# A change to a kernel

A Trainium2 kernel in raw Bass. Each change is traced through the code before it is run; then its result is given, and at the end why.

## The inputs

From the reference program:

~~~python
D_MODEL = 1024
BATCH = 1
SEQ = 512
DEPTH = 4
N_MIXERS = 3
N_A_LAYERS = (DEPTH + 2) // 3
N_B_LAYERS = (DEPTH + 1) // 3
N_C_LAYERS = DEPTH // 3
HEAD_DIM = 64
EPS = 1e-6
A_GROUPS = ((128, 1), (512, 4), (2048, 16))
A_N_GROUPS = len(A_GROUPS)
A_HEADS = 8
A_BLOCK = 128
A_IN = 3 * A_N_GROUPS * A_HEADS * HEAD_DIM
A_OUT = A_HEADS * HEAD_DIM
B_HEADS = 16
B_KV_HEADS = 4
B_IDX_HEADS = 8
B_IDX_DIM = 64
B_TOPK_MAX = 256
B_BLOCK = 128
B_SPLITS = (B_HEADS * HEAD_DIM, B_KV_HEADS * HEAD_DIM, B_KV_HEADS * HEAD_DIM,
            B_IDX_HEADS * B_IDX_DIM, B_IDX_DIM, B_IDX_HEADS)
B_IN = sum(B_SPLITS)
B_OUT = B_HEADS * HEAD_DIM
C_HEADS = 8
C_KDIM = 128
C_VDIM = 128
C_CONV = 4
C_CHUNK = 64
C_CONV_CH = 2 * C_HEADS * C_KDIM + C_HEADS * C_VDIM
C_SPLITS = (C_CONV_CH, C_HEADS * C_VDIM, C_HEADS, C_HEADS)
C_IN = sum(C_SPLITS)
C_OUT = C_HEADS * C_VDIM
D_FF = 4 * D_MODEL
NUM_BUCKETS = 32
MAX_DISTANCE = 2048
A_BIAS_COLS = A_N_GROUPS * A_HEADS
def setup_inputs(seed: int = 0) -> dict:
    key = jax.random.key(seed)
    ks = jax.random.split(key, 21)
    def nrm(k, shape, scale):
        return jax.random.normal(k, shape, jnp.float32) * scale
    def gain(k, shape):
        return 1.0 + 0.05 * jax.random.normal(k, shape, jnp.float32)
    dt = jnp.exp(jax.random.uniform(ks[20], (N_C_LAYERS, C_HEADS), jnp.float32, math.log(1e-3), math.log(1e-1)))
    return {
        'x': nrm(ks[0], (BATCH, SEQ, D_MODEL), 1.0),
        'rel_bias': nrm(ks[1], (NUM_BUCKETS, N_BIAS_COLS), 0.5),
        'norm_mix': gain(ks[2], (DEPTH, D_MODEL)),
        'norm_mlp': gain(ks[3], (DEPTH, D_MODEL)),
        'mlp_w1': nrm(ks[4], (DEPTH, D_MODEL, D_FF), D_MODEL ** -0.5),
        'mlp_w2': nrm(ks[5], (DEPTH, D_FF, D_MODEL), D_FF ** -0.5),
        'a_w_in': nrm(ks[6], (N_A_LAYERS, D_MODEL, A_IN), D_MODEL ** -0.5),
        'a_q_gain': gain(ks[7], (N_A_LAYERS, HEAD_DIM)),
        'a_k_gain': gain(ks[8], (N_A_LAYERS, HEAD_DIM)),
        'a_w_out': nrm(ks[9], (N_A_LAYERS, A_OUT, D_MODEL), A_OUT ** -0.5),
        'b_w_in': nrm(ks[10], (N_B_LAYERS, D_MODEL, B_IN), D_MODEL ** -0.5),
        'b_q_gain': gain(ks[11], (N_B_LAYERS, HEAD_DIM)),
        'b_k_gain': gain(ks[12], (N_B_LAYERS, HEAD_DIM)),
        'b_w_out': nrm(ks[13], (N_B_LAYERS, B_OUT, D_MODEL), B_OUT ** -0.5),
        'c_w_in': nrm(ks[14], (N_C_LAYERS, D_MODEL, C_IN), D_MODEL ** -0.5),
        'c_conv_w': nrm(ks[15], (N_C_LAYERS, C_CONV, C_CONV_CH), C_CONV ** -0.5),
        'c_a_log': jnp.log(jax.random.uniform(ks[16], (N_C_LAYERS, C_HEADS), jnp.float32, 1.0, 16.0)),
        'c_dt_bias': jnp.log(jnp.expm1(dt)),
        'c_o_gain': gain(ks[17], (N_C_LAYERS, C_VDIM)),
        'c_w_out': nrm(ks[18], (N_C_LAYERS, C_OUT, D_MODEL), C_OUT ** -0.5),
    }
def setup_inputs(seed=0):
    import zlib
    import numpy as np
    out = dict(_drawn_inputs(seed))
    spreads = {}
    factors = {'a_q_gain': 4.203, 'a_k_gain': 4.045, 'b_q_gain': 8.0, 'b_k_gain': 8.0, 'c_o_gain': 3.905}
    for name, (base, spread) in spreads.items():
        noise = np.random.default_rng([zlib.crc32(name.encode()), seed]).standard_normal(out[name].shape)
        drawn = base * np.exp(spread * noise) if base else spread * noise
        out[name] = __import__('jax').numpy.asarray(drawn.astype(out[name].dtype))
    for name, factor in factors.items():
        out[name] = (out[name] * factor).astype(out[name].dtype)
    return out
~~~

## The kernel

This version passes the check below. Parts that the changes do not touch are left out, as marked.

~~~python
import math
from contextlib import ExitStack
import concourse.bass as bass
import numpy as np
from concourse import mybir
F32 = mybir.dt.float32
F32R = mybir.dt.float32r
ALU = mybir.AluOpType
ACT = mybir.ActivationFunctionType
AX = mybir.AxisListType
P = 128
TOK = 512
NB = TOK // P
# ... lines 14 to 25 left out
C_HEADS = 8
# ... lines 27 to 31 left out
A_NEAR, A_FAR, RW = RW_B, RW_B + 384, RW_B + 640
# ... lines 33 to 47 left out
G_BK = G_BQ + 1
G_CO = G_BK + 1
G_CONV = G_CO + 1
NPARAM = G_CONV + 4 * 3 * C_HEADS
M_ID, M_ONES, M_HALVES = 0, 1, 2
M_CAUSAL, M_DECAY, M_PAST, M_LEVEL = 3, 4, 5, 6
LEVELS = 7
NMASK = M_LEVEL + LEVELS
COMMON_MASKS = 4
KINDS = (0, 1, 2, 0)
def plan():
    chunks = []
# ... lines 60 to 77 left out
def trunk(nc, x_in, rel_bias, params, c_gates, masks, bucket_rows, bias_mask, mlp_w1, mlp_w2,
          a_w_in, a_w_out, b_w_in, b_w_out, c_w_in, c_w_out, out, layers=range(DEPTH)):
    CHUNKS = [c for c in plan() if c[1] in layers]
    N = len(CHUNKS)
    first_chunk, chunk_at, tile0 = {}, {}, [0]
# ... lines 83 to 86 left out
    raw_value, at = [], [0, 0]
# ... lines 88 to 93 left out
    with ExitStack() as ctx:
        def sb(name, shape, dt=F32):
            return ctx.enter_context(nc.sbuf_tensor(name, shape, dt))
        def sem(name):
            return ctx.enter_context(nc.semaphore(name))
        x = sb("x", [P, CT, TOK])
        h_hi, h_lo = sb("h_hi", [P, CT, TOK], F32R), sb("h_lo", [P, CT, TOK], F32R)
        g_hi, g_lo = sb("g_hi", [P, CT, TOK], F32R), sb("g_lo", [P, CT, TOK], F32R)
# ... lines 102 to 104 left out
        par = sb("par", [P, NPARAM])
        com = sb("com", [P, COMMON_MASKS, P])
        eps_col, eps2_col, eps2p_col = (sb(name, [P, 1]) for name in ("eps_col", "eps2_col", "eps2p_col"))
        ident, ones, halves, causal = (com[:, k, :] for k in range(COMMON_MASKS))
        sq = [sb(f"sq{k}", [P, TOK])[:] for k in range(2)]
        ss, rs, em = (sb(name, [P, TOK])[:] for name in ("ss", "rs", "em"))
# ... lines 111 to 114 left out
        def part(n):
            a = arena[:, taken[0]:taken[0] + n]
            taken[0] += n
            assert taken[0] <= ARENA, taken[0]
            return a
# ... lines 120 to 129 left out
        bank = [ctx.enter_context(nc.psum_tensor(f"bank{k}", [P, TOK], F32)) for k in range(8)]
        lin_bank = bank[0:2]
        stat_bank = bank[7]
        bias_dram = nc.dram_tensor("bias_scratch", [BIAS_COLS, RW], F32, kind="Internal").ap()
# ... lines 134 to 143 left out
        copied = sem("copied")
# ... lines 145 to 154 left out
        yh_done, yl_done = sem("yh_done"), sem("yl_done")
# ... lines 156 to 166 left out
        gate_step, gate_ln, gates_ready = sem("gate_step"), sem("gate_ln"), sem("gates_ready")
        gate_exp, cols_turned, cols_copied = sem("gate_exp"), sem("cols_turned"), sem("cols_copied")
        gates_summed, cmask_loaded, col_exp = sem("gates_summed"), sem("cmask_loaded"), sem("col_exp")
        conv_step, conv_done, tanh_done, silu_done = sem("conv_step"), sem("conv_done"), sem("tanh_done"), sem("silu_done")
        qsquared, k_turned, k_squared = sem("qsquared"), sem("k_turned"), sem("k_squared")
        k_summed, k_log, k_rms, k_cols = sem("k_summed"), sem("k_log"), sem("k_rms"), sem("k_cols")
        rows_spread, age_done = sem("rows_spread"), sem("age_done")
        decay_done, grow_done = sem("decay_done"), sem("grow_done")
        kk_done, kv_turned, kv_scaled = sem("kk_done"), sem("kv_turned"), sem("kv_scaled")
        level0_done, qkd_done = sem("level0_done"), sem("qkd_done")
        at_raw, at_done, atl_done = sem("at_raw"), sem("at_done"), sem("atl_done")
        u_done, t_turned, t_init, t_done = sem("u_done"), sem("t_turned"), sem("t_init"), sem("t_done")
        w_done, w_copied, tw_done = sem("w_done"), sem("w_copied"), sem("tw_done")
        wt_done, wt_copied = sem("wt_done"), sem("wt_copied")
# ... lines 181 to 187 stand in the diff
            at_y += {0: A_PAIRS, 1: B_PAIRS, 2: C_HEADS}[KINDS[i]]
        q_first, copy_first, at_q, at_c = {}, {}, 0, 0
# ... lines 190 to 248 left out
        def cols():
            return part(NB * C_HEADS).rearrange("p (c h) -> p c h", c=NB)
        gc_col, beta_col, e_last, k_decay, beta_g = (cols() for _ in range(5))
# ... lines 252 to 268 stand in the diff
        m_level = [cmask[:, 2 + k, :] for k in range(LEVELS)]
        gate_rows = Wm.rearrange("p c n -> p (c n)")[0:GATE_A + C_HEADS, :]
        gate_cols = bank[2][:, 0:NB * (GATE_A + C_HEADS)].rearrange("p (c n) -> p c n", c=NB)
# ... lines 272 to 289 left out
        def chunks(m):
            return m.rearrange("p (c n) -> p c n", c=NB)
        def bk4(k):
            return bank[k][:].rearrange("p (c n) -> p c n", c=NB)
        def halves_of(m, k, second):
            v = m.rearrange("p c (b z s) -> p c b z s", z=2, s=1 << k)
# ... lines 296 to 304 stand in the diff
            return f, z, B_ORDER[z]
        def b_masked(u):
            f, z, _ = b_unit(u)
# ... lines 308 to 314 left out
        def b_ended(i, s):
            lo, hi = b_fill(s)
# ... lines 317 to 337 left out
        def a_ended(i, G):
            lo, hi = a_share(G)
# ... lines 340 to 344 left out
        def by_class(m):
# ... lines 346 to 353 stand in the diff
            def load(n, dst, src):
                sp.dma_start(dst, src).then_inc(raw_loaded[n % 2], 16)
            def rows(w, c0, cols, kt=CT, r0=0):
                return w[r0:r0 + kt * P, c0:c0 + cols].rearrange("(k p) n -> p k n", p=P)
            def chunk(n):
                stage, i, k, kt, _ = CHUNKS[n]
# ... lines 360 to 373 left out
                elif stage == "bo":
                    z, c0 = k // 2, TOK * (k % 2)
                    for s in range(2):
                        r0 = (8 * z + 4 * s) * HD
                        src = b_w_out[0][r0:r0 + 4 * HD, c0:c0 + TOK].rearrange("(t p) n -> p t n", p=HD)
# ... lines 379 to 435 left out
        def _(pool):
# ... lines 437 to 446 left out
            def split_ahead(m):
                if m + 2 < N:
                    split(m + 2)
            def qk_scale(kind, Q, dst):
                pool.wait_ge(qrs_done, Q + 1)
                nc.gpsimd.tensor_tensor(dst, dst, mem[kind]["rs"], ALU.mult).then_inc(qk_ready, 1)
# ... lines 453 to 461 left out
                def part(G):
                    for k, n, t in a_ended(i, G - 1):
                        qk_scale(0, a_q(i, k, n, t), a_qk_tile(k, t - tile0[n]))
# ... lines 465 to 524 left out
            def mixer_c(i):
# ... lines 526 to 528 left out
                for h in range(C_HEADS):
                    pool.wait_ge(at_done, h + 1)
                    for k in range(1, LEVELS):
                        if k > 3:
# ... lines 533 to 540 stand in the diff
            nc.gpsimd.memset(eps2p_col[:], EPS * EPS * P).then_inc(scaled, 1)
# ... lines 542 to 561 left out
        def _(act):
# ... lines 563 to 570 left out
            def round_ahead(m):
                if m + 2 < N:
                    rounding(m + 2)
# ... lines 574 to 614 left out
            def mlp(li, i, m):
                n = first_chunk["mlp", i]
                T, G, X = tile0[n], 8 * QUARTERS * li, added(li, True)
# ... lines 618 to 697 left out
                def part(G):
                    for k, n, t in a_ended(i, G - 1):
                        qk_rms(0, a_q(i, k, n, t))
                    for x in a_ended(i, G):
                        ended(*x)
# ... lines 703 to 833 left out
            def c_tanh(i, items):
                for h, k in items:
                    n = tanh_index(h, k)
                    if n >= 2:
                        act.wait_ge(silu_done, n - 1)
                    if k < 3:
                        act.wait_ge(conv_done, 3 * h + k + 1)
# ... lines 841 to 847 stand in the diff
                t0 = tile0[n0]
                act.dma_start(cmask, masks[M_DECAY * P:, :].rearrange("(k p) n -> p k n", p=P)).then_inc(cmask_loaded, 16)
                act.dma_start(gate_in, c_gates[0:1, :].to_broadcast([P, 2 * C_HEADS])).then_inc(cmask_loaded, 16)
# ... lines 851 to 870 left out
                def key_squares(h):
                    act.wait_ge(k_turned, h + 1)
                    if h:
                        act.wait_ge(k_summed, h)
                    nc.scalar.activation(ksq, bk4(4), ACT.Square).then_inc(k_squared, 1)
                def key_scales(h):
                    act.wait_ge(k_summed, h + 1)
                    if h:
                        act.wait_ge(k_cols, h)
                    nc.scalar.activation(k_ln, k_sum, ACT.Ln, bias=eps_col[:]).then_inc(k_log, 1)
                    act.wait_ge(k_log, h + 1)
# ... lines 882 to 932 stand in the diff
            act.dma_start(bmask_sb[0:BIAS_COLS, :], bias_mask).then_inc(const_loaded, 16)
            act.preload_act_table_set("natural_log_exp_and_others")
            act.wait_ge(const_loaded, 80)
            nc.scalar.activation(par[:, G_AQ:G_AQ + 2], par[:, G_AQ:G_AQ + 2], ACT.Copy, scale=-HD ** -0.5).then_inc(scaled, 1)
            nc.scalar.activation(par[:, G_BQ:G_BQ + 1], par[:, G_BQ:G_BQ + 1], ACT.Copy, scale=-HD ** -0.5).then_inc(scaled, 1)
# ... lines 938 to 954 left out
        def _(dve):
# ... lines 956 to 988 left out
            def mlp(li, i, m):
                T, G, X = tile0[first_chunk["mlp", i]], 8 * QUARTERS * li, added(li, True)
# ... lines 991 to 1062 left out
                def low(f):
                    dve.wait_ge(yh_done, y_first[i] + f + 1)
                    nc.vector.tensor_tensor(g_lo[:, f, :], o_near[f % 2], g_hi[:, f, :].bitcast(F32),
                                            ALU.subtract).then_inc(yl_done, 1)
                def part(G):
                    for k, n, t in a_ended(i, G):
                        add_eps(0, a_q(i, k, n, t), ("query" if t == tile0[n] else "key", k % 3 > 0))
# ... lines 1070 to 1167 left out
                def low(f):
                    dve.wait_ge(yh_done, y_first[i] + f + 1)
                    nc.vector.tensor_tensor(g_lo[:, f, :], byf, g_hi[:, f, :].bitcast(F32), ALU.subtract).then_inc(yl_done, 1)
# ... lines 1171 to 1201 left out
            def c_copy(i, h, k):
                dve.wait_ge(lin_done, tile0[first_chunk["chd", i]] + 4 * h + k + 1)
                b = lin_bank[k % 2][:]
                if k < 3:
                    t = 3 * h + k
                    if t >= 2:
# ... lines 1208 to 1214 stand in the diff
                for s in steps:
                    w = par[:, G_CONV + (3 - s) * 3 * C_HEADS + k * C_HEADS + h:][:, 0:1]
                    if s == 0:
                        dve.wait_ge(copied, copy_first[i] + 2 + 4 * h + k + 1)
                        nc.vector.tensor_scalar(y, xt, w, None, ALU.mult).then_inc(conv_step, 1)
                    else:
                        dve.wait_ge(conv_step, 3 * t + s)
                        nc.vector.scalar_tensor_tensor(y[:, s:], xt[:, :TOK - s], w, y[:, s:], ALU.mult,
                                                       ALU.add).then_inc(conv_step if s < 3 else conv_done, 1)
# ... lines 1224 to 1230 stand in the diff
                def link(ins):
# ... lines 1232 to 1258 left out
            def mixer_c(li, i):
# ... lines 1260 to 1278 left out
                def key_sums(h):
                    dve.wait_ge(k_squared, h + 1)
                    nc.vector.tensor_reduce(k_sum, ksq, AX.X, ALU.add).then_inc(k_summed, 1)
                def key_cols(h):
                    dve.wait_ge(k_rms, h + 1)
                    nc.vector.scalar_tensor_tensor(gc_k, k_ln, 0.5, gc_col[:, :, h], ALU.mult, ALU.add)
                    nc.vector.tensor_tensor(beta_k, k_inv, beta_col[:, :, h], ALU.mult)
                    nc.vector.tensor_tensor(beta_gk, k_inv, beta_g[:, :, h], ALU.mult)
# ... lines 1287 to 1318 stand in the diff
                    dve.wait_ge(at_raw, h + 1)
                    nc.vector.tensor_tensor(at, at, bk4(3), ALU.mult).then_inc(at_done, 1)
                    dve.wait_ge(at_done, h + 1)
                    nc.vector.tensor_tensor(Um, at, m_level[0].unsqueeze(1).to_broadcast([P, NB, P]),
                                            ALU.mult).then_inc(level0_done, 1)
# ... lines 1324 to 1335 stand in the diff
                            a = halves_of(Tm, k, False)
# ... lines 1337 to 1374 stand in the diff
                ins = nc.vector.tensor_tensor(bias_rows[0:BIAS_COLS, a:z], bank[(2, 3, 6)[k]][0:BIAS_COLS, 0:z - a],
                                              bmask_sb[0:BIAS_COLS, a:z], ALU.add)
# ... lines 1377 to 1398 left out
        def _(pe):
# ... lines 1400 to 1443 left out
            def out_ahead(i, j, lo, hi):
                n0 = first_chunk["out", i]
                kt = CHUNKS[n0][3]
                assert hi <= 24 * (kt - 1) // kt
                product(n0, tile0[n0] + j, (g_hi, g_lo), kt, lo, hi, yl_done, y_first[i], None)
# ... lines 1449 to 1521 left out
            def mlp(li, i):
                n = first_chunk["mlp", i]
                G, X = 8 * QUARTERS * li, added(li, True)
# ... lines 1525 to 1566 left out
                def fill(G):
                    lo, hi = a_share(G)
                    for j, (k, n, t) in enumerate(a_tiles(i)):
                        a, b = max(lo, 24 * j), min(hi, 24 * j + 24)
                        if a < b:
                            tile(n, t, a - 24 * j, b - 24 * j)
                    for k, n, t in a_ended(i, G - 1):
                        sum_qk(0, a_q(i, k, n, t))
# ... lines 1575 to 1665 left out
            def mixer_b(li, i):
# ... lines 1667 to 1739 left out
                def fill(s):
                    lo, hi = b_fill(s)
                    for k in range(8):
                        a, z = max(lo, 12 * k), min(hi, 12 * k + 12)
                        if a < z:
                            n = chunk_at["bo", i, k // 4]
                            product(n, tile0[n] + k % 4, (g_hi, g_lo), 4, 2 * (a - 12 * k), 2 * (z - 12 * k), yl_done,
                                    y_first[i], "quad")
                    if s in (B_UNITS + 1, B_UNITS + 2):
                        n = chunk_at["bo", i, 2]
                        product(n, tile0[n] + s - B_UNITS - 1, (g_hi, g_lo), 4, 0, 18, yl_done, y_first[i], "quad")
# ... lines 1751 to 1763 left out
            def in_halves(out, lhsT, rhs, start, stop):
                for z in (0, HD):
                    mm = nc.tensor.matmul(out[z:z + HD], lhsT[:, z:z + HD], rhs, start=start, stop=stop)
                return mm
            def mixer_c(li, i):
                n0, n1 = first_chunk["cab", i], first_chunk["chd", i]
                product(n0, tile0[n0], H, CT, 0, 24, hl_done, 16 * li, None)
                norm(2 * li)
# ... lines 1772 to 1780 stand in the diff
                            if a < z:
                                product(n1 + 2 * h + k // 2, tile0[n1] + 4 * h + k, H, CT, a - 24 * k, z - 24 * k, None, 0, None)
                fill(0, 0, 12)
                pe.wait_ge(copied, copy_first[i] + 2)
# ... lines 1785 to 1788 left out
                fill(0, 12, 34)
                pe.wait_ge(gates_ready, 1)
# ... lines 1791 to 1839 stand in the diff
                        else:
                            pe.wait_ge(t_done, 5 * h + k - 1)
                        pe.wait_ge(atl_done, 6 * h + k)
# ... lines 1843 to 1849 stand in the diff
                            pe.wait_ge(qkd_done, h + 1)
# ... lines 1851 to 1854 left out
                        for c in range(NB):
# ... lines 1856 to 1899 stand in the diff
                mm = nc.tensor.matmul(bank[(2, 3, 6)[k]][0:BIAS_COLS, 0:z - a], rb_in[0:BUCKETS, :], bucket_sb[0:BUCKETS, a:z],
# ... lines 1901 to 1926 left out
    part = np.log(d / np.float32(exact)) / np.float32(math.log(2048 / exact)) * np.float32(BUCKETS - exact)
# ... lines 1928 to 1944 left out
    rows = np.zeros((BUCKETS, RW), np.float32)
    rows[t5_bucket(np.maximum(dist, 0)), np.arange(RW)] = np.where(dist >= 0, -1.0, 0.0)
# ... lines 1947 to 1982 left out
~~~

## The check

Each version is built for the chip and then run in the instruction-level simulator with its race detector on. The run must end, and the outputs must be finite and agree with the reference within bounds. A version can fail by a data race, a semaphore race, a deadlock, NaN or inf, wrong values, a read of memory that it has not written, or a refusal by the build. The simulator fills memory that was never written with NaN and refuses most reads of bytes that still belong to an earlier tile.

## Change 1, to the kernel above

~~~diff
--- before.py
+++ after.py
@@ -181,7 +181,7 @@
         vn_done, vn_copied, ds_done, state_done = sem("vn_done"), sem("vn_copied"), sem("ds_done"), sem("state_done")
         o_done, osq_done, osum_done, oln_done, ors_done = (sem("o_done"), sem("osq_done"), sem("osum_done"),
                                                            sem("oln_done"), sem("ors_done"))
-        on_done, y32_done = sem("on_done"), sem("y32_done")
+        on_done, y32_done, qsum_done = sem("on_done"), sem("y32_done"), sem("qsum_done")
         y_first, at_y = {}, 0
         for i in layers:
             y_first[i] = at_y
@@ -252,17 +252,17 @@
         gz, ge, gu, gl_, gd, gr = (cols() for _ in range(6))
         cx = [part(TOK) for _ in range(2)]
         cy = [[part(TOK) for _ in range(3)] for _ in range(2)]
-        cg = [part(TOK) for _ in range(2)]
+        cg = [part(TOK) for _ in range(3)]
         cth = [part(TOK) for _ in range(2)]
         csq, ors, on = sq, em, ss
         ksq = part(TOK).rearrange("p (c n) -> p c n", c=NB)
         k_sum, k_ln, k_inv, gc_k, beta_k, beta_gk, decay_k = (part(NB) for _ in range(7))
         def four():
             return part(TOK).rearrange("p (c n) -> p c n", c=NB)
-        qe, grow, decay, qkd, at = (four() for _ in range(5))
+        grow, decay, at = (four() for _ in range(3))
         atl = [four() for _ in range(3)]
-        Tm, Um, Wm = four(), four(), four()
-        v_beta, k_beta, k_dec, wt = four(), four(), four(), four()
+        Tm, Wm, k_beta, wt = four(), four(), four(), four()
+        Ums, qes, qkds, v_betas, k_decs = ([four(), four()] for _ in range(5))
         vn = [part(P) for _ in range(2)]
         state = part(P)
         m_decay, m_past = cmask[:, 0, :], cmask[:, 1, :]
@@ -296,9 +296,13 @@
             return v[:, :, :, 1 if second else 0, :]
         def packed(bank_k, k):
             return bank[bank_k][:, 0:NB * 64].rearrange("p (c b s) -> p c b s", c=NB, s=1 << k)
-        FILL = dict(rows=33, t=37, wt=79, vn=(83, 83, 83, 83), o=83, osum=96)
-        FILL_W = {k: 37 + 7 * k - 4 for k in range(1, LEVELS)}
-        FILL_TW = {k: 37 + 7 * k for k in range(1, LEVELS)}
+        LAST = C_HEADS - 1
+        def ds_bank(h):
+            return bank[1] if h < LAST - 1 else bank[4]
+        def wt_bank(h):
+            return 1 if h < LAST else 4
+        def sum_bank(h):
+            return bank[0] if h < LAST - 1 else bank[4] if h < LAST else bank[3]
         mem = {0: dict(sq=[asq], rs=ars), 1: dict(sq=bsq, rs=brs)}
         def b_unit(u):
             f, z = divmod(u, NB)
@@ -346,8 +350,8 @@
             return m.rearrange("p (j r) -> p r j", r=NB)
         def tanh_index(h, k):
             if k == 3:
-                return 4 * h + 3 + (3 if h + 1 < C_HEADS else 0)
-            return k if h == 0 else 4 * h - 1 + k
+                return min(4 * h + 9, 24 + h)
+            return k + (3 * h if h < 2 else 4 * h - 2)
         block = ctx.enter_context(nc.Block())
         @block.sync
         def _(sp):
@@ -533,8 +537,9 @@
                             pool.wait_ge(w_done, 6 * h + k - 3)
                         nc.gpsimd.tensor_tensor(atl[k % 3], at, m_level[k].unsqueeze(1).to_broadcast([P, NB, P]),
                                                 ALU.mult).then_inc(atl_done, 1)
+                        if k == 3 and h + 1 < C_HEADS:
+                            split_ahead(n0 + 3 + 2 * h)
                     if h + 1 < C_HEADS:
-                        split_ahead(n0 + 3 + 2 * h)
                         split_ahead(n0 + 4 + 2 * h)
             nc.gpsimd.memset(eps_col[:], EPS).then_inc(scaled, 1)
             nc.gpsimd.memset(eps2_col[:], EPS * EPS).then_inc(scaled, 1)
@@ -841,7 +846,7 @@
                         src = cy[h % 2][k]
                     else:
                         act.wait_ge(copied, copy_first[i] + 2 + 4 * h + 4)
-                        src = cg[h % 2]
+                        src = cg[h % 3]
                     nc.scalar.activation(cth[n % 2], src, ACT.Tanh).then_inc(tanh_done, 1)
             def mixer_c(li, i):
                 n0, n1 = first_chunk["cab", i], first_chunk["chd", i]
@@ -882,51 +887,74 @@
                     nc.scalar.activation(k_inv, k_ln, ACT.Exp, scale=-0.5).then_inc(k_rms, 1)
                 def query_squares(h):
                     if h:
-                        act.wait_ge(osum_done, h)
+                        act.wait_ge(qsum_done, h)
                     nc.scalar.activation(csq[1], cy[h % 2][0], ACT.Square, scale=EPS ** 0.5 * P).then_inc(qsquared, 1)
+                def new_values(h, c):
+                    if 0 <= h:
+                        act.wait_ge(vn_done, 4 * h + c + 1)
+                        nc.scalar.activation(vn[c % 2], bk4(5)[:, c, :], ACT.Copy).then_inc(vn_copied, 1)
+                def output_squares(h):
+                    act.wait_ge(o_done, h + 1)
+                    nc.scalar.activation(csq[0], bank[2][:], ACT.Square).then_inc(osq_done, 1)
+                def output_norm(h):
+                    act.wait_ge(osum_done, h + 1)
+                    nc.scalar.activation(ors, sum_bank(h)[:], ACT.Ln, bias=eps2p_col[:], scale=1.0 / P).then_inc(oln_done, 1)
+                    act.wait_ge(oln_done, h + 1)
+                    nc.scalar.activation(ors, ors, ACT.Exp, scale=-0.5).then_inc(ors_done, 1)
+                def high(h):
+                    act.wait_ge(y32_done, h + 1)
+                    nc.scalar.activation(g_hi[:, h, :], on, ACT.Copy).then_inc(yh_done, 1)
                 key_squares(0)
                 key_scales(0)
                 round_ahead(n1 + 1)
                 for h in range(C_HEADS):
-                    nxt = h + 1 < C_HEADS
+                    nxt, r = h + 1 < C_HEADS, h - 1
                     act.wait_ge(rows_spread, h + 1)
                     nc.scalar.activation(grow, bk4(2), ACT.Exp).then_inc(grow_done, 1)
                     act.wait_ge(age_done, h + 1)
                     nc.scalar.activation(decay, decay, ACT.Exp).then_inc(decay_done, 1)
                     act.preload_act_table_set("exp_and_others")
+                    if nxt:
+                        c_tanh(i, [(h + 1, 0)])
+                        round_ahead(n1 + 2 * h + 2)
                     act.wait_ge(t_turned, h + 1)
                     nc.scalar.activation(Tm, bk4(2), ACT.Copy).then_inc(t_init, 1)
+                    if nxt:
+                        c_tanh(i, [(h + 1, 1)])
                     for k in range(1, LEVELS):
                         act.wait_ge(w_done, 6 * h + k)
                         nc.scalar.activation(Wm, bk4(3), ACT.Copy).then_inc(w_copied, 1)
+                        if k <= NB:
+                            new_values(r, k - 1)
+                        if k == 1 and nxt:
+                            round_ahead(n1 + 2 * h + 3)
                         if k == 3 and nxt:
-                            round_ahead(n1 + 2 * h + 2)
+                            c_tanh(i, [(h + 1, 2)])
+                            key_squares(h + 1)
+                        if k == 4:
+                            if r >= 0:
+                                c_tanh(i, [(r, 3)])
+                                output_squares(r)
+                            act.preload_act_table_set("natural_log_exp_and_others")
                         if k == 5:
-                            query_squares(h)
-                    if nxt:
-                        c_tanh(i, [(h + 1, 0), (h + 1, 1)])
+                            if r >= 0:
+                                output_norm(r)
+                            if nxt:
+                                key_scales(h + 1)
+                    query_squares(h)
                     act.wait_ge(wt_done, h + 1)
-                    nc.scalar.activation(wt, bk4(4), ACT.Copy, scale=-1.0).then_inc(wt_copied, 1)
-                    for c in range(NB):
-                        act.wait_ge(vn_done, 4 * h + c + 1)
-                        nc.scalar.activation(vn[c % 2], bk4(5)[:, c, :], ACT.Copy).then_inc(vn_copied, 1)
-                        if c == 0:
-                            c_tanh(i, ([(h + 1, 2)] if nxt else []) + [(h, 3)])
-                            act.preload_act_table_set("natural_log_exp_and_others")
-                        if c == 2 and nxt:
-                            key_squares(h + 1)
-                    if nxt:
-                        key_scales(h + 1)
-                    act.wait_ge(o_done, h + 1)
-                    nc.scalar.activation(csq[0], bank[2][:], ACT.Square).then_inc(osq_done, 1)
-                    act.wait_ge(osum_done, h + 1)
-                    nc.scalar.activation(ors, bank[3][:], ACT.Ln, bias=eps2p_col[:], scale=1.0 / P).then_inc(oln_done, 1)
-                    act.wait_ge(oln_done, h + 1)
-                    nc.scalar.activation(ors, ors, ACT.Exp, scale=-0.5).then_inc(ors_done, 1)
-                    act.wait_ge(y32_done, h + 1)
-                    nc.scalar.activation(g_hi[:, h, :], on, ACT.Copy).then_inc(yh_done, 1)
-                    if nxt:
-                        round_ahead(n1 + 2 * h + 3)
+                    nc.scalar.activation(wt, bk4(wt_bank(h)), ACT.Copy, scale=-1.0).then_inc(wt_copied, 1)
+                    if r >= 0:
+                        high(r)
+                for c in range(NB):
+                    new_values(LAST, c)
+                    if c == 0:
+                        c_tanh(i, [(LAST, 3)])
+                    if c == 1:
+                        act.preload_act_table_set("natural_log_exp_and_others")
+                output_squares(LAST)
+                output_norm(LAST)
+                high(LAST)
             act.dma_start(par[:], params).then_inc(const_loaded, 16)
             act.dma_start(bucket_sb[0:BUCKETS, :], bucket_rows).then_inc(const_loaded, 16)
             act.dma_start(rb_in[0:BUCKETS, :], rel_bias).then_inc(const_loaded, 16)
@@ -1208,7 +1236,7 @@
                         dve.wait_ge(conv_done, t - 1)
                     nc.vector.tensor_tensor(cx[t % 2], b, rs, ALU.mult).then_inc(copied, 1)
                 else:
-                    nc.vector.scalar_tensor_tensor(cg[h % 2], b, 0.5, rs, ALU.mult, ALU.mult).then_inc(copied, 1)
+                    nc.vector.scalar_tensor_tensor(cg[h % 3], b, 0.5, rs, ALU.mult, ALU.mult).then_inc(copied, 1)
             def conv_steps(i, h, k, steps):
                 t = 3 * h + k
                 y, xt = cy[h % 2][k], cx[t % 2]
@@ -1224,7 +1252,7 @@
             def silu(h, k):
                 n = tanh_index(h, k)
                 dve.wait_ge(tanh_done, n + 1)
-                y = cy[h % 2][k] if k < 3 else cg[h % 2]
+                y = cy[h % 2][k] if k < 3 else cg[h % 3]
                 nc.vector.scalar_tensor_tensor(y, cth[n % 2], 1.0, y, ALU.add, ALU.mult).then_inc(silu_done, 1)
             def c_gates_steps(i):
                 step = [0]
@@ -1287,32 +1315,42 @@
                     if h == 0:
                         dve.wait_ge(col_exp, 4)
                     nc.vector.tensor_tensor(decay_k, k_inv, k_decay[:, :, h], ALU.mult).then_inc(k_cols, 1)
-                def keys_scaled(h, k):
-                    if k == 1:
-                        dve.wait_ge(kv_turned, h + 1)
-                        nc.vector.tensor_tensor(v_beta, bk4(5), beta_col[:, :, h:h + 1].to_broadcast([P, NB, P]), ALU.mult)
-                    elif k == 2:
-                        nc.vector.tensor_tensor(k_beta, bk4(4), spread(beta_gk), ALU.mult)
-                    elif k == 3:
-                        nc.vector.tensor_tensor(k_dec, bk4(4), spread(decay_k), ALU.mult).then_inc(kv_scaled, 1)
+                def keys_scaled(h):
+                    nc.vector.tensor_tensor(k_beta, bk4(4), spread(beta_gk), ALU.mult)
+                    nc.vector.tensor_tensor(k_decs[h % 2], bk4(4), spread(decay_k), ALU.mult).then_inc(kv_scaled, 1)
+                def state_step(h, c):
+                    dve.wait_ge(ds_done, 3 * h + c + 1)
+                    src = ds_bank(h)[:, 0:P]
+                    if c == 0:
+                        nc.vector.tensor_copy(state, src).then_inc(state_done, 1)
+                    else:
+                        nc.vector.scalar_tensor_tensor(state, state, e_last[:, c, h:h + 1], src, ALU.mult,
+                                                       ALU.add).then_inc(state_done, 1)
+                def output(h):
+                    dve.wait_ge(ors_done, h + 1)
+                    nc.vector.scalar_tensor_tensor(on, bank[2][:], par[:, G_CO:G_CO + 1], ors, ALU.mult,
+                                                   ALU.mult).then_inc(on_done, 1)
+                    dve.wait_ge(on_done, h + 1)
+                    dve.wait_ge(silu_done, tanh_index(h, 3) + 1)
+                    nc.vector.tensor_tensor(on, on, cg[h % 3], ALU.mult).then_inc(y32_done, 1)
                 def low(h):
                     dve.wait_ge(yh_done, y_first[i] + h + 1)
                     nc.vector.tensor_tensor(g_lo[:, h, :], on, g_hi[:, h, :].bitcast(F32), ALU.subtract).then_inc(yl_done, 1)
                 def spread(col):
                     return col.unsqueeze(2).to_broadcast([P, NB, P])
-                beside = {1: ((0, (0, 1, 2)),), 2: ((1, None), (0, (3,))), 3: ((1, (0, 1)),), 4: ((1, (2, 3)),),
-                          5: ((2, None), (2, (0,))), 6: ((2, (1, 2, 3)),)}
                 key_sums(0)
                 key_cols(0)
                 for h in range(C_HEADS):
-                    nxt = h + 1 < C_HEADS
+                    nxt, r = h + 1 < C_HEADS, h - 1
+                    Um = Ums[h % 2]
                     dve.wait_ge(k_cols, h + 1)
                     dve.wait_ge(grow_done, h + 1)
                     for c in range(NB):
                         ins = nc.vector.scalar_tensor_tensor(decay[:, c, :], bk4(2)[:, c, :], gc_k[:, c:c + 1],
                                                              m_decay, ALU.subtract, ALU.add)
                     ins.then_inc(age_done, 1)
-                    keys_scaled(h, 1)
+                    dve.wait_ge(kv_turned, h + 1)
+                    nc.vector.tensor_tensor(v_betas[h % 2], bk4(5), beta_col[:, :, h:h + 1].to_broadcast([P, NB, P]), ALU.mult)
                     dve.wait_ge(kk_done, h + 1)
                     dve.wait_ge(decay_done, h + 1)
                     nc.vector.tensor_tensor(at, bk4(6), decay, ALU.mult).then_inc(at_raw, 1)
@@ -1324,12 +1362,22 @@
                     dve.wait_ge(level0_done, h + 1)
                     nc.vector.tensor_tensor(Um, ident.unsqueeze(1).to_broadcast([P, NB, P]), Um,
                                             ALU.subtract).then_inc(u_done, 1)
-                    nc.vector.tensor_tensor(qkd, bk4(7), decay, ALU.mult).then_inc(qkd_done, 1)
+                    nc.vector.tensor_tensor(qkds[h % 2], bk4(7), decay, ALU.mult).then_inc(qkd_done, 1)
                     if nxt:
                         c_copy(i, h + 1, 0)
-                    nc.vector.tensor_tensor(qe, chunks(cy[h % 2][0]), grow, ALU.mult)
-                    if h:
-                        low(h - 1)
+                        conv_steps(i, h + 1, 0, range(4))
+                        c_copy(i, h + 1, 1)
+                    keys_scaled(h)
+                    if nxt:
+                        conv_steps(i, h + 1, 1, range(4))
+                        silu(h + 1, 0)
+                        c_copy(i, h + 1, 2)
+                    nc.vector.tensor_tensor(qes[h % 2], chunks(cy[h % 2][0]), grow, ALU.mult)
+                    if r >= 1:
+                        low(r - 1)
+                    if nxt:
+                        silu(h + 1, 1)
+                        c_copy(i, h + 1, 3)
                     for k in range(1, LEVELS):
                         dve.wait_ge(tw_done, 6 * h + k)
                         if k < LEVELS - 1:
@@ -1337,38 +1385,31 @@
                             nc.vector.tensor_tensor(a, a, packed(6, k), ALU.subtract).then_inc(t_done, 1)
                         a = halves_of(Um, k, True)
                         nc.vector.tensor_tensor(a, a, packed(7, k), ALU.subtract).then_inc(u_done, 1)
-                        keys_scaled(h, k if k > 1 else 0)
-                        for tile, steps in beside[k] if nxt else ():
-                            if steps is None:
-                                c_copy(i, h + 1, tile)
-                            else:
-                                conv_steps(i, h + 1, tile, steps)
-                    if nxt:
-                        silu(h + 1, 0)
-                        silu(h + 1, 1)
-                    for c in range(NB - 1):
-                        dve.wait_ge(ds_done, 3 * h + c + 1)
-                        src = bank[6 + c % 2][:, 0:P]
-                        if c == 0:
-                            nc.vector.tensor_copy(state, src).then_inc(state_done, 1)
+                        if k < NB and r >= 0:
+                            state_step(r, k - 1)
+                        if nxt:
+                            if k == 1:
+                                conv_steps(i, h + 1, 2, (0, 1, 2))
+                            if k == 2:
+                                conv_steps(i, h + 1, 2, (3,))
+                            if k == 3:
+                                silu(h + 1, 2)
+                        if k == 4:
+                            if r >= 0:
+                                silu(r, 3)
                             if nxt:
-                                silu(h + 1, 2)
-                            silu(h, 3)
-                        else:
-                            nc.vector.scalar_tensor_tensor(state, state, e_last[:, c, h:h + 1], src, ALU.mult,
-                                                           ALU.add).then_inc(state_done, 1)
-                    if nxt:
-                        key_sums(h + 1)
-                        key_cols(h + 1)
-                    dve.wait_ge(ors_done, h + 1)
-                    nc.vector.scalar_tensor_tensor(on, bank[2][:], par[:, G_CO:G_CO + 1], ors, ALU.mult,
-                                                   ALU.mult).then_inc(on_done, 1)
-                    dve.wait_ge(on_done, h + 1)
-                    dve.wait_ge(silu_done, tanh_index(h, 3) + 1)
-                    nc.vector.tensor_tensor(on, on, cg[h % 2], ALU.mult).then_inc(y32_done, 1)
-                    if nxt:
-                        c_copy(i, h + 1, 3)
-                low(C_HEADS - 1)
+                                key_sums(h + 1)
+                        if k == 5 and nxt:
+                            key_cols(h + 1)
+                    if r >= 0:
+                        output(r)
+                low(LAST - 1)
+                for c in range(NB - 1):
+                    state_step(LAST, c)
+                    if c == 0:
+                        silu(LAST, 3)
+                output(LAST)
+                low(LAST)
             dve.wait_ge(bias_mm, 1)
             for k in range(3):
                 a, z = TOK * k, min(RW, TOK * k + TOK)
@@ -1772,9 +1813,7 @@
                 def fill(h, lo, hi):
                     if h == C_HEADS:
                         for j in range(2):
-                            a, z = (min(max(v - 48 * j, 0), 48) * 21 // 48 for v in (lo, hi))
-                            if a < z:
-                                out_ahead(i, j, a, z)
+                            out_ahead(i, j, lo, hi)
                     else:
                         for k in range(4):
                             a, z = max(lo, 24 * k), min(hi, 24 * k + 24)
@@ -1791,49 +1830,82 @@
                 nc.tensor.matmul(bank[3][:, 0:32], m_past, flat(gr), start=True, stop=True)
                 nc.tensor.matmul(bank[4][:, 0:32], ones, flat(gr), start=True, stop=True).then_inc(gates_summed, 1)
                 fill(0, 34, 96)
-                def key_products(h):
+                def key_keys(h):
                     pe.wait_ge(silu_done, tanh_index(h, 1) + 1)
-                    q, k = chunks(cy[h % 2][0]), chunks(cy[h % 2][1])
+                    k = chunks(cy[h % 2][1])
                     for c in range(NB):
                         nc.tensor.matmul(bk4(6)[:, c, :], k[:, c, :], k[:, c, :], start=True, stop=True)
+                def key_queries(h):
+                    q, k = chunks(cy[h % 2][0]), chunks(cy[h % 2][1])
                     for c in range(NB):
                         mm = nc.tensor.matmul(bk4(7)[:, c, :], k[:, c, :], q[:, c, :], start=True, stop=True)
                     mm.then_inc(kk_done, 1)
-                def turn_keys(h):
+                def turn_keys(h, part):
                     pe.wait_ge(silu_done, tanh_index(h, 1) + 1)
-                    pe.wait_ge(wt_copied, h) if h else pe.wait_ge(col_exp, 3)
-                    for c in range(NB):
+                    pe.wait_ge(kv_scaled, h) if h else pe.wait_ge(col_exp, 3)
+                    for c in part:
                         mm = nc.tensor.transpose(bk4(4)[:, c, :], chunks(cy[h % 2][1])[:, c, :], ident)
-                    mm.then_inc(k_turned, 1)
+                    if part[-1] == NB - 1:
+                        mm.then_inc(k_turned, 1)
                 def turn_values(h):
                     pe.wait_ge(silu_done, tanh_index(h, 2) + 1)
                     for c in range(NB):
                         mm = nc.tensor.transpose(bk4(5)[:, c, :], chunks(cy[h % 2][2])[:, c, :], ident)
                     mm.then_inc(kv_turned, 1)
-                turn_keys(0)
-                key_products(0)
+                def beta_rows(h):
+                    pe.wait_ge(k_cols, h + 1)
+                    for c in range(NB):
+                        nc.tensor.transpose(bk4(3)[:, c, :], beta_k[:, c:c + 1].to_broadcast([P, P]), ident)
+                def gate_rows_spread(h):
+                    for c in range(NB):
+                        mm = nc.tensor.transpose(bk4(2)[:, c, :], gc_col[:, c, h:h + 1].to_broadcast([P, P]), ident)
+                    mm.then_inc(rows_spread, 1)
+                def query_sum(h):
+                    pe.wait_ge(qsquared, h + 1)
+                    nc.tensor.matmul(sum_bank(h)[:], ones, csq[1], start=True, stop=False).then_inc(qsum_done, 1)
+                def output_sum(h):
+                    pe.wait_ge(osq_done, h + 1)
+                    nc.tensor.matmul(sum_bank(h)[:], ones, csq[0], start=False, stop=True).then_inc(osum_done, 1)
+                def added_values(h, c):
+                    mm = nc.tensor.matmul(bk4(5)[:, c, :], Ums[h % 2][:, c, :], v_betas[h % 2][:, c, :], start=True, stop=c == 0)
+                    if c == 0:
+                        mm.then_inc(vn_done, 1)
+                def from_state(h, c):
+                    pe.wait_ge(wt_copied, h + 1)
+                    pe.wait_ge(state_done, 3 * h + c)
+                    nc.tensor.matmul(bk4(5)[:, c, :], wt[:, c, :], state, start=False, stop=True).then_inc(vn_done, 1)
+                    nc.tensor.matmul(bk4(2)[:, c, :], state, qes[h % 2][:, c, :], start=True, stop=False)
+                def to_state(h, c):
+                    pe.wait_ge(vn_copied, 4 * h + c + 1)
+                    if c < NB - 1:
+                        nc.tensor.matmul(ds_bank(h)[:, 0:P], k_decs[h % 2][:, c, :], vn[c % 2], start=True,
+                                         stop=True).then_inc(ds_done, 1)
+                        added_values(h, c + 1)
+                    mm = nc.tensor.matmul(bk4(2)[:, c, :], vn[c % 2], qkds[h % 2][:, c, :], start=c == 0, stop=True)
+                    if c == NB - 1:
+                        mm.then_inc(o_done, 1)
+                turn_keys(0, range(NB))
+                key_keys(0)
+                key_queries(0)
                 turn_values(0)
+                pe.wait_ge(cols_copied, 1)
+                pe.wait_ge(gates_ready, 2)
+                beta_rows(0)
+                gate_rows_spread(0)
                 for h in range(C_HEADS):
-                    filled = [0]
-                    def filler(to):
-                        fill(h + 1, filled[0], to)
-                        filled[0] = to
-                    if h:
-                        pe.wait_ge(on_done, h)
-                    else:
-                        pe.wait_ge(cols_copied, 1)
-                        pe.wait_ge(gates_ready, 2)
-                    pe.wait_ge(k_cols, h + 1)
-                    for k, col in ((2, gc_col[:, :, h]), (3, beta_k)):
-                        for c in range(NB):
-                            mm = nc.tensor.transpose(bk4(k)[:, c, :], col[:, c:c + 1].to_broadcast([P, P]), ident)
-                    mm.then_inc(rows_spread, 1)
-                    filler(FILL["rows"])
+                    nxt, r = h + 1 < C_HEADS, h - 1
+                    Um = Ums[h % 2]
+                    evicted = copy_first[i] + 2 + 4 * (h + 1)
+                    if h >= 2:
+                        pe.wait_ge(oln_done, h - 1)
+                    fill(h + 1, 0, 24 if nxt else 6)
+                    pe.wait_ge(wt_copied, h)
+                    fill(h + 1, 24 if nxt else 6, 72 if nxt else 15)
                     pe.wait_ge(u_done, 7 * h + 1)
                     for c in range(NB):
                         mm = nc.tensor.transpose(bk4(2)[:, c, :], Um[:, c, :], ident)
                     mm.then_inc(t_turned, 1)
-                    filler(FILL["t"])
+                    fill(h + 1, 72 if nxt else 15, 96 if nxt else 18)
                     for k in range(1, LEVELS):
                         if k == 1:
                             pe.wait_ge(t_init, h + 1)
@@ -1843,7 +1915,23 @@
                         for c in range(NB):
                             mm = nc.tensor.matmul(bk4(3)[:, c, :], atl[k % 3][:, c, :], Tm[:, c, :], start=True, stop=True)
                         mm.then_inc(w_done, 1)
-                        filler(FILL_W[k])
+                        if r >= 0:
+                            if k == 1:
+                                added_values(r, 0)
+                                if nxt:
+                                    pe.wait_ge(copied, evicted + 3)
+                                    query_sum(r)
+                            if 2 <= k <= NB:
+                                from_state(r, k - 1)
+                            if k == 5:
+                                if not nxt:
+                                    query_sum(r)
+                                output_sum(r)
+                        if nxt:
+                            if k in (2, 3):
+                                turn_keys(h + 1, range(2 * k - 4, 2 * k - 2))
+                            if k == 6:
+                                key_keys(h + 1)
                         pe.wait_ge(w_copied, 6 * h + k)
                         pe.wait_ge(u_done, 7 * h + k)
                         if k == 1:
@@ -1856,44 +1944,38 @@
                             mm = in_halves(packed(7, k)[:, c], Wm[:, c, :], halves_of(Um, k, True)[:, c],
                                                   start=True, stop=True)
                         mm.then_inc(tw_done, 1)
-                        filler(FILL_TW[k])
+                        if k <= NB and r >= 0:
+                            if k == 1 and nxt:
+                                pe.wait_ge(copied, evicted + 4)
+                            to_state(r, k - 1)
+                        if k == 4 and nxt:
+                            turn_values(h + 1)
+                        if k == 6 and nxt:
+                            beta_rows(h + 1)
                     pe.wait_ge(u_done, 7 * h + 7)
                     pe.wait_ge(kv_scaled, h + 1)
+                    if nxt:
+                        pe.wait_ge(copied, evicted + 4)
+                    else:
+                        pe.wait_ge(oln_done, h)
                     for c in range(NB):
-                        mm = nc.tensor.matmul(bk4(4)[:, c, :], k_beta[:, c, :], Um[:, c, :], start=True, stop=True)
+                        mm = nc.tensor.matmul(bk4(wt_bank(h))[:, c, :], k_beta[:, c, :], Um[:, c, :], start=True, stop=True)
                     mm.then_inc(wt_done, 1)
-                    filler(FILL["wt"])
-                    def added_values(c):
-                        return nc.tensor.matmul(bk4(5)[:, c, :], Um[:, c, :], v_beta[:, c, :], start=True, stop=c == 0)
-                    added_values(0).then_inc(vn_done, 1)
-                    for c in range(NB):
-                        if c:
-                            if c == 1:
-                                pe.wait_ge(wt_copied, h + 1)
-                            pe.wait_ge(state_done, 3 * h + c)
-                            nc.tensor.matmul(bk4(5)[:, c, :], wt[:, c, :], state, start=False, stop=True).then_inc(vn_done, 1)
-                            nc.tensor.matmul(bk4(2)[:, c, :], state, qe[:, c, :], start=True, stop=False)
-                        if c == 1:
-                            pe.wait_ge(qsquared, h + 1)
-                            nc.tensor.matmul(bank[3][:], ones, csq[1], start=True, stop=False)
-                        if c == 2 and h + 1 < C_HEADS:
-                            turn_keys(h + 1)
-                        filler(FILL["vn"][c])
-                        pe.wait_ge(vn_copied, 4 * h + c + 1)
-                        if c < NB - 1:
-                            nc.tensor.matmul(bank[6 + c % 2][:, 0:P], k_dec[:, c, :], vn[c % 2], start=True,
-                                             stop=True).then_inc(ds_done, 1)
-                            added_values(c + 1)
-                        mm = nc.tensor.matmul(bk4(2)[:, c, :], vn[c % 2], qkd[:, c, :], start=c == 0, stop=True)
-                    mm.then_inc(o_done, 1)
-                    if h + 1 < C_HEADS:
-                        key_products(h + 1)
-                    filler(FILL["o"])
-                    pe.wait_ge(osq_done, h + 1)
-                    nc.tensor.matmul(bank[3][:], ones, csq[0], start=False, stop=True).then_inc(osum_done, 1)
-                    if h + 1 < C_HEADS:
-                        turn_values(h + 1)
-                    filler(FILL["osum"])
+                    if nxt:
+                        key_queries(h + 1)
+                        if r >= 0:
+                            pe.wait_ge(on_done, r + 1)
+                        gate_rows_spread(h + 1)
+                added_values(LAST, 0)
+                pe.wait_ge(on_done, LAST)
+                query_sum(LAST)
+                for c in range(NB):
+                    if c:
+                        from_state(LAST, c)
+                    if c < 3:
+                        fill(C_HEADS, 18 + c, 19 + c)
+                    to_state(LAST, c)
+                output_sum(LAST)
             pe.wait_ge(const_loaded, 80)
             for k in range(3):
                 a, z = TOK * k, min(RW, TOK * k + TOK)
~~~

### Trace

1. Hunks in order.
 - A semaphore `qsum_done` is added.
 - `cg` goes to three buffers. `Ums, qes, qkds, v_betas, k_decs` become pairs.
 - `FILL` tables go. `ds_bank` is bank 1 for h<6, else 4. `wt_bank` is 1 for h<7, else 4. `sum_bank` is 0 for h<6, 4 for h=6, 3 for h=7.
 - `tanh_index` is reordered.
 - Pool: one `split_ahead` moves to k==3.
 - ACT: head h-1's values, squares and norm run inside head h's level loop, with a tail for head 7.
 - DVE: convolution and silu move forward. State steps and output run one head late.
 - PE: `fill(C_HEADS)` now gives both j the same range. `key_products` splits. The recurrence of r=h-1 sits between levels, and fills come before the loop.

2. Does `tanh_index` match both queues? Heads 0 and 1 give 0..5. In head 1 ACT issues (2,0..2)=6,7,8, then (0,3)=min(9,24)=9. In head 2, (3,*)=10..12 and (1,3)=13. In head 6, (7,*)=26..28 and (5,3)=29. Head 7 gives (6,3)=30 and the tail 31. DVE calls `silu` in the same order. Reuse of `cth[n % 2]` is held by `silu_done >= n-1`.

3. Are convolution counts in order? DVE runs tile 0 steps 0..3, tile 1 steps 0..3, then tile 2 steps (0,1,2) and (3). `conv_step` waits 3t+s, with three increments per tile, so they agree. Copies go 0,1,2,3, matching `evicted + k + 1`.

4. Three `cg` buffers: in iteration h, `c_copy(h+1,3)` writes slot (h+1)%3, last used by head h-2. `output(h-2)` is issued in iteration h-1 on DVE, and before `cg` is next touched there `low(h-2)` waits on `yh_done`, which `high(h-2)` raises after its wait on `y32_done` from `output(h-2)`. Head h-1, still live, holds another slot.

5. Bank 0, heads 0..6. `query_sum(r)` waits for `copied >= evicted+3`, which is tile 2's eviction. `output_norm` reads the bank, and the next iteration's fill waits `oln_done >= h-1`. For h=7 that is 6, head 5, the last head that uses bank 0 for sums. Ordered.

6. Bank 1, a middle trip h=3, r=2. `to_state(2,0)` follows `copied >= evicted+4`. Each later write follows `from_state`, with `state_done >= 3*2+c`, so the DVE read is over. At k=4 the wait is for 9, the third `ds` read. Then `wt_done` is signalled from bank 1. In h=4, `fill(5,0,24)` is tile 0 only (bank 0). Next comes `pe.wait_ge(wt_copied, 4)`, and only then tile 1 in bank 1. The wait sits exactly between the banks.

7. The same place for h=7. The calls are `fill(8, 0, 6)`, then `pe.wait_ge(wt_copied, 7)`, then `fill(8, 6, 15)`. The C_HEADS branch is `for j in range(2): out_ahead(i, j, lo, hi)`, so the first call runs j=0 and j=1, each with matmuls 0..5. The tiles are `tile0[n0]` and `tile0[n0]+1`. `product` is left out, but `lin_bank = bank[0:2]` and `c_copy`'s `lin_bank[k % 2]` show that consecutive linear tiles alternate banks 0 and 1. Whatever the parity, one of the two starts in bank 1 before the wait.

8. Who still reads bank 1? `wt_bank(6)` is 1. At the end of iteration 6 PE writes head 6's wt there, and ACT reads it with `nc.scalar.activation(wt, bk4(wt_bank(h)), ACT.Copy, scale=-1.0)`, which raises `wt_copied` to 7. Does another wait order that read before the PE write? In between PE waits `on_done >= 6` (from `output(5)`, resting on `ors_done` 6, which ACT reaches at k==5) and `oln_done >= 6`, also k==5. Both precede the wt copy in ACT's stream. `key_queries(7)` and `gate_rows_spread(7)` add no ACT wait from after it.

9. Could waits inside `product` cover it? Eviction of the last linear tile in bank 1 is `c_copy(7,3)`, early in iteration 6. The out chunk's rounding comes from `round_ahead(n1 + 14)` before head 6's `t_init`, and its split from Pool after k=3; both precede the copy. The operand wait is on `yl_done`: `hi <= 24*(kt-1)//kt` indicates three matmuls per k-tile, so matmuls 0..5 need y heads 0 and 1, long done. Only `high(5)`, after the wt copy, would carry the order through `low(5)`, and that belongs to matmuls 15..17. The access is unordered. The Trainium skill's PSUM page says a TensorE write and a ScalarE read of one bank and quadrant at once raise a collision, so semaphores must guard by bank. Besides that, the new matmuls overwrite values ACT may not have copied.

10. Other bank moves. At h=7, `to_state(6,0)` writes bank 4 while `keys_scaled(7)` may read it. `fill(8,15,18)` comes earlier and, under the same reading, waits for `low(5)`, which DVE issues after `keys_scaled(7)`; this appears covered. Head 7's wt in bank 4 follows `oln_done >= 7`, so `sum_bank(6)` has been read. `sum_bank(7)` is bank 3, after `w_copied` of level 6.

11. Bank 6: `key_keys(h+1)` at k=6 comes after level 5's wait on `t_done`? Correction: the printed `t_done >= 5h+k-1` at the top of k=6 gives 5h+5, the DVE read of level 5; level 6 does not write bank 6. Bank 7: `key_queries` follows `u_done >= 7h+7`. Bank 2: `gate_rows_spread(h+1)` follows `on_done >= r+1`. Bank 5: `turn_values(h+1)` follows `vn_copied >= 4r+4`.

12. Deadlock? In head h, fills for tiles 2 and 3 need `c_copy` 0 and 1. DVE reaches them using `rows_spread`, `kv_turned` and `kk_done`, all issued earlier by PE. ACT's rounding for n1+2h+4 needs tiles 0 and 1, issued before `t_turned`. Pool's split follows that rounding. No cycle appears. The last fills 18..20 need `low(6)`, which DVE issues after `output(6)`, before any head 7 state.

13. Weighing: the last-head fill writes bank 1 ahead of `wt_copied >= 7` on every schedule, with no alternative chain in the printed lines. The race detector should meet this on the head 6 to head 7 handover. The remaining uncertainty is `product`'s unseen bank choice and waits. The forecast is a data race in PSUM bank 1.

Verdict before the run: it fails with a data race (chance of passing: 17 in 100).

### Result

The version failed with a data race.

~~~text
PsumBankConflict: PSUM bank conflict (core 0): Activation READ(bank1) and the earlier PE WRITE(bank1) both use PSUM bank 1, partitions 0-31, and nothing orders them: the earlier instruction is PE instruction #7624 and engine Activation is only synchronized with PE instructions through #7609.
Prior Instruction I-16098 :  PE Matmult wait:S[yl_done]>=13 out=[dt.float32@bank1_set:[[512, 128], [1, 512]]] in=[dt.float32r@g_hi_set:[[4096, 128], [1, 512]], dt.float32r@w_hi0_set+128:[[2048, 128], [1, 128]]] start_tensor_calc=True stop_tensor_calc=False tile_size=(128, 128) tile_position=(0, 0) 
Current Instruction I-3960 : ACT Activation wait:S[wt_done]>=7 out=[dt.float32@arena_set+13332:[[20840, 128], [1, 512]]] in=[dt.float32@bank1_set:[[512, 128], [1, 512]], 0, -1, 0] func=ActivationFunctionType.Copy  update:S[wt_copied]++1
~~~

## Trying a fix

Steps 7 and 8 found this. PE #7624, the `yl_done>=13` matmul into bank 1, is in `fill(8, 0, 6)`; ACT I-3960 is the wt copy after `wt_done>=7`, synchronized through #7609. A repair must put `wt_copied >= 7` before either out tile.

~~~diff
--- before.py
+++ after.py
@@ -1899,7 +1899,8 @@
                     if h >= 2:
                         pe.wait_ge(oln_done, h - 1)
-                    fill(h + 1, 0, 24 if nxt else 6)
+                    if nxt:
+                        fill(h + 1, 0, 24)
                     pe.wait_ge(wt_copied, h)
-                    fill(h + 1, 24 if nxt else 6, 72 if nxt else 15)
+                    fill(h + 1, 24 if nxt else 0, 72 if nxt else 15)
                     pe.wait_ge(u_done, 7 * h + 1)
                     for c in range(NB):
~~~

Both out tiles now start after ACT has read head 6's wt from bank 1. The wait already stood in this iteration and PE signals `wt_done` 7 before it, so no cycle arises. Matmuls 0 to 14 still run once per tile. Bank 4 in head 7 looks ordered by `low(5)`, `oln_done` 7 and `vn_copied` 29; the left-out `product` and a second fault in the unexecuted tail remain the risk. Chance of passing: 84 in 100.

The patched version passed the check.

The race in bank 1 is gone, and the rest of the program passed the simulator, with no chip run. The patch cures the fault but adds more order than needed. "must put `wt_copied >= 7` before either out tile" is too strong: the tile in bank 1 alone needs it. The patch gives up the overlap of the bank 0 tile's first six matmuls with the copy. That `low(5)` orders bank 4 rests on the left-out `product`.

## Why change 1 failed

The rule comes from the message, and from the Trainium skill's PSUM page: a TensorE write and a ScalarE read of one bank and quadrant must be separated by a semaphore. Before the change wt went to bank 4, which the filler matmuls do not use. A run on a chip could go wrong, depending on timing: a collision error and wrong reads, or wt overwritten before it is copied (not run).

The trace in hindsight. The forecast was right. Steps 7 and 8 decided it, and step 9 closed the last escape. Step 5's heading is false: "Bank 0, heads 0..6". `sum_bank` gives bank 0 to heads 0..5 and bank 4 to head 6; the step's own ending names head 5 as the last on bank 0. The bank choice inside `product`, which steps 7 and 9 inferred from `lin_bank` because its body is left out, is borne out by the message, as is step 9's reading that these matmuls wait on `yl_done`. The bank 4 doubt of step 10 rests on `product`'s unseen waits; the patched version keeps `fill(8,15,18)` and the bank 4 lines and passes in the simulator.

To carry over. When a temporary result moves into a bank that filler matmuls also use, check for every trip, the last with its different filler above all, which banks are written before the wait on the copy out of that bank.
